# A change to a kernel

A Trainium2 kernel in raw Bass. Each change is traced through the code before it is run; then its result is given, and at the end why.

## The inputs

From the reference program:

~~~python
D_MODEL = 1024
BATCH = 1
SEQ = 256
DEPTH = 2
DEC_BATCH = 8
DEC_SEQ = 1
PAST_LEN = 2048
PAGE_SIZE = 128
POOL_WIDTH = D_MODEL // 2
POOL_WINDOWS = (2, 4, 8, 16)
N_POOL_GROUPS = len(POOL_WINDOWS)
POOL_GROUP = POOL_WIDTH // N_POOL_GROUPS
POOL_STATE = max(POOL_WINDOWS) - 1
SSM_WIDTH = D_MODEL // 2
SSM_GROUP = 16
N_SSM_GROUPS = SSM_WIDTH // SSM_GROUP
SSM_STATE = 64
DT_MIN = 1e-3
DT_MAX = 1e-1
IN_WIDTH = POOL_WIDTH + SSM_WIDTH + 2 * D_MODEL
D_FF = 11 * D_MODEL // 4
N_EXPERTS = 8
TOP_K = 2
D_FF_EXPERT = 7 * D_MODEL // 2
N_DENSE = (DEPTH + 1) // 2
N_MOE = DEPTH // 2
ALPHA = (2.0 * DEPTH) ** 0.25
BETA = (8.0 * DEPTH) ** -0.25
LN_EPS = 1e-5
kernel_name = "hybrid_pool_s5_deepnorm_moe_step"
~~~

The reference program's inputs, by name, type and shape:

~~~text
x_prompt: float32 [1, 256, 1024]
x_sample: float32 [8, 1, 1024]
state_pool: float32 [2, 8, 15, 512]
state_ssm_re: float32 [2, 8, 32, 64]
state_ssm_im: float32 [2, 8, 32, 64]
ln1_g: float32 [2, 1024]
ln1_b: float32 [2, 1024]
w_in: float32 [2, 1024, 3072]
b_in: float32 [2, 3072]
w_pool: float32 [2, 4, 128, 128]
pool_scale: float32 [2, 512]
lambda_re: float32 [2, 32, 64]
lambda_im: float32 [2, 32, 64]
log_dt: float32 [2, 32]
b_re: float32 [2, 32, 64, 16]
b_im: float32 [2, 32, 64, 16]
c_re: float32 [2, 32, 16, 64]
c_im: float32 [2, 32, 16, 64]
d_skip: float32 [2, 32, 16]
w_glu: float32 [2, 512, 512]
b_glu: float32 [2, 512]
w_proj_a: float32 [2, 512, 1024]
w_proj_b: float32 [2, 512, 1024]
w_out: float32 [2, 1024, 1024]
ln2_g: float32 [2, 1024]
ln2_b: float32 [2, 1024]
w_ffn_gate: float32 [1, 1024, 2816]
w_ffn_up: float32 [1, 1024, 2816]
w_ffn_down: float32 [1, 2816, 1024]
w_router: float32 [1, 1024, 8]
b_router: float32 [1, 8]
w_moe_gate: float32 [1, 8, 1024, 3584]
w_moe_up: float32 [1, 8, 1024, 3584]
w_moe_down: float32 [1, 8, 3584, 1024]
~~~

## The kernel

This version passes the check below. Parts that the changes do not touch are left out, as marked.

~~~python
import math
from contextlib import ExitStack
import concourse.bass as bass
from concourse import mybir
F32 = mybir.dt.float32
F32R = mybir.dt.float32r
I32 = mybir.dt.int32
ALU = mybir.AluOpType
ACT = mybir.ActivationFunctionType
AX = mybir.AxisListType
P = 128
D = 1024
KD = D // P
SEQ = 256
NDEC = 8
T = SEQ + NDEC
TILES = ((0, P), (P, P), (2 * P, NDEC))
DEPTH = 2
CHUNK = 8
NCH = SEQ // CHUNK
UC = NCH + NDEC
# ... lines 22 to 26 left out
NG = 32
# ... lines 28 to 32 left out
NFT = FF // P
NE = 8
FE = 7 * D // 2
FCH = 512
NFC = FE // FCH
ALPHA = (2.0 * DEPTH) ** 0.25
# ... lines 39 to 45 left out
NBANK = 8
MAXPASS = 3 * NE
# ... lines 48 to 54 left out
        for key, at in [(("ub", l), PW), (("ua", l), 0)] + [(("gate", l, n), PW + SW + 512 * n) for n in range(4)]:
# ... lines 56 to 75 left out
for _f in range(NFC + 1):
# ... lines 77 to 81 left out
def psum_plan():
    tiles = [(("x", k), "ad"[k % 2]) for k in range(KD)]
# ... lines 84 to 86 left out
    for l in range(DEPTH):
# ... lines 88 to 98 left out
        tiles += [(("pa", l, m), "d") for m in range(KD)]
        tiles += [(("y", l, i), "ad"[i % 2]) for i in range(NG // 4)]
        tiles += [(("yt", l, k), "a") for k in range(4)] + [(("ytd", l), "a"), (("state", l), "a"), (("stated", l), "a")]
        tiles += [(("glu", l, m), "a") for m in range(4)]
        tiles += [(("pb", l, m), "d") for m in range(KD)] + [(("out", l, m), "d") for m in range(KD)]
        tiles += [(("mean", l, 0), "d"), (("var", l, 0), "d")]
        if l == 0:
            for f in range(NFT):
                tiles += [(("fg", f), "a"), (("fu", f), "d")]
                if f == 3:
                    tiles += [(("ct", 1, r), "d") for r in range(2)]
# ... lines 110 to 116 stand in the diff
        self.keys = [k for k, _ in tiles]
        self.filled = {k: i + 1 for i, (k, _) in enumerate(tiles)}
        count = {"a": 0, "d": 0}
        self.emptied = {}
        for k, owner in tiles:
            count[owner] += 1
# ... lines 123 to 143 stand in the diff
            return ctx.enter_context(nc.sbuf_tensor(name, shape, dt))
        def sem(name):
            return ctx.enter_context(nc.semaphore(name))
# ... lines 147 to 153 stand in the diff
        colD = sb("colD", [P, 8])
        dskT = sb("dskT", [GC, DEPTH * NG])
        tiny = sb("tiny", [P, 20, DEPTH * NQ])
        powv = sb("powv", [P, 2, NQ, CHUNK])
        scr = sb("scr", [P, 2, NQ * NCH // 2])
        ident = sb("ident", [P, P])
        tri = sb("tri", [P, P])
        ones = sb("ones", [P, P])
        avg = sb("avg", [P, P])
        iota = sb("iota", [P, P])
        pmask = sb("pmask", [NDEC * PSTATE, 4, NDEC])
# ... lines 165 to 173 left out
        npass_i = sb("npass_i", [1, 1], I32)
# ... lines 175 to 177 left out
        with ExitStack() as early:
            def sb_early(name, shape):
                return early.enter_context(nc.sbuf_tensor(name, shape, F32))
# ... lines 181 to 195 left out
        xg_hi = sb("xg_hi", [P, KD, P], F32R)
        xg_lo = sb("xg_lo", [P, KD, P], F32R)
# ... lines 198 to 203 left out
        hT = wide_t[:, 0:NFT, :]
# ... lines 205 to 219 left out
        def block3(a, x, y, z=None):
            if z is None:
                return part(a, "p (x y) -> p x y", x=x, of=(x, y))
            return part(a, "p (x y z) -> p x y z", x=x, y=y, of=(x, y, z))
        toep = block3(0, NG, P)
        w1T = [block3(4096 + 2048 * r, NQ, P) for r in range(2)]
        vmat = [block3(8192 + 2304 * r, NQ, NPOW, GC) for r in range(2)]
        w1n = [block3(WORK + 2048 * r, NQ, CHUNK, GC) for r in range(2)]
        kern = block3(WORK, NG, P)
        utok = block3(WORK, NG, CHUNK, GC)
        ytok = block3(WORK, CHUNK, NG, GC)
        ucol = block3(WORK + 4096, NG, UC)
        sprev = [block3(WORK + 4096 + NG * UC + NQ * UC * r, NQ, UC) for r in range(2)]
        turned = [r_all[:, 4 * T + 512 * r:4 * T + 512 * r + 512].rearrange("p (q c) -> p q c", q=NQ) for r in range(2)]
        mixed = [wide[:, 20 * T + 512 * r:20 * T + 512 * r + 512].rearrange("p (q c) -> p q c", q=NQ) for r in range(2)]
# ... lines 235 to 258 stand in the diff
        dsk = r_all[0:DEPTH * NG, 3 * P:3 * P + GC]
        iota_i = r_all[:, 4 * P:5 * P].bitcast(I32)
        rows = [spool[0:PSTATE, :], rows_d[:, :]]
        bank = [ctx.enter_context(nc.psum_tensor(f"bank{i}", [P, 512], F32)) for i in range(NBANK)]
        landed = [sem(f"weights_landed{i}") for i in range(RING)]
        used = sem("weights_used")
        filled = sem("tiles_filled")
        emptied = {"a": sem("tiles_emptied_by_act"), "d": sem("tiles_emptied_by_dve")}
        x_in, prm_in, cols_in, layer_in, router_in, lnb_in, stored = map(
            sem, ("x_in", "params_in", "columns_in", "layer_in", "router_in", "lnb_in", "stored"))
        pool_step, dve_step = sem("gpsimd_step"), sem("dve_step")
        const_ready, prm_rows, prm_ready = sem("constants_ready"), sem("prm_rows_ready"), sem("params_transposed")
        exp_arg, exp_ready, trig_arg, trig_ready = map(sem, ("exp_arg", "exp_ready", "trig_arg", "trig_ready"))
        vmat_ready, w1n_ready = sem("vmat_ready"), sem("w1n_ready")
        kern_ready, toep_zero, toep_ready, utok_zero = map(sem, ("kern_ready", "toep_zero", "toep_ready", "utok_zero"))
        udec_ready = sem("udec_ready")
        gelu_arg, gelu_tanh, y_ready, ob_ready, m_ready = map(
            sem, ("gelu_arg", "gelu_tanh", "y_ready", "ob_ready", "merged_ready"))
        centred, squared, std_ready, norm_ready, x_next = map(
            sem, ("centred", "squared", "std_ready", "norm_ready", "x_next"))
        rows_out, states_out = sem("rows_out"), sem("states_out")
        sel_ready, rexp_arg, rexp_ready, npass_ready = map(
# ... lines 281 to 287 stand in the diff
            return bank[tiles.bank[key]]
        def wait_emptied(eng, key):
# ... lines 290 to 296 stand in the diff
            eng.wait_ge(emptied[owner],
                        i * per_pass.count[owner] + (tiles.count[owner] + n - back * per_pass.count[owner]))
        def landed_slot(eng, s, i):
            at = n_plan + s
            eng.wait_ge(landed[at % RING], i * (16 * PER_PASS // RING) + 16 * (at // RING + 1))
# ... lines 302 to 304 left out
        def load_columns(eng, which, signal):
            for at, name, n in which:
                src = w[name].rearrange("l n -> (l n)").rearrange("(r n) -> r n", n=P)[0:n, :]
                eng.dma_start(cols[at:at + n, :], src).then_inc(signal, 16)
        LAYER_DMAS = 10
        def all_passes(eng):
            eng.wait_ge(npass_ready, 1)
            return eng.Fori(0, eng.value_load(npass_i[0:1, 0:1], min_val=NE, max_val=MAXPASS))
        block = ctx.enter_context(nc.Block())
        @block.sync
        def _(sp):
# ... lines 316 to 345 left out
            sp.wait_ge(npass_ready, 1)
            npass = sp.value_load(npass_i[0:1, 0:1], min_val=NE, max_val=MAXPASS)
# ... lines 348 to 352 left out
        def _(pool):
            n_step = 0
            def step(ins):
                nonlocal n_step
                n_step += 1
                ins.then_inc(pool_step, 1)
                pool.wait_ge(pool_step, n_step)
            def ready(ins):
# ... lines 361 to 373 left out
            pool.memset(utok[NCH:UC, :, :, :], 0.0).then_inc(utok_zero, 1)
# ... lines 375 to 395 left out
            for l in range(DEPTH):
                pool.dma_start(pool_s[l, :, 0:PSTATE - 1, :].rearrange("b r n -> b (r n)"),
                               w["state_pool"][l, :, 1:PSTATE, :].rearrange("b r n -> b (r n)")).then_inc(stored, 16)
                if l == 1:
                    toeplitz(l)
                    pool.wait_ge(toep_ready, 16 * CHUNK * 2)
                    pool.memset(utok[NCH:UC, :, :, :], 0.0).then_inc(utok_zero, 1)
# ... lines 403 to 408 left out
                for r, (one, dec) in enumerate(((re_p, re_s), (im_p, im_s))):
                    pool.dma_start(one[l].rearrange("a g p -> (a g p)").rearrange("(q n) -> q n", n=P),
                                   srow_p[:, r, :]).then_inc(states_out, 16)
                    pool.dma_start(dec[l].rearrange("b g p -> (b g p)").rearrange("(q n) -> q n", n=P),
# ... lines 413 to 418 stand in the diff
                pool.wait_ge(y_out, h + 1)
                if m == P:
                    for jl in range(4):
                        pool.dma_start(y_prompt[0].rearrange("(c j) n -> j c n", j=CHUNK)[4 * h + jl],
                                       acc[32 * jl:32 * jl + 32, h, :]).then_inc(stored, 16)
                        n_stored += 1
                else:
                    pool.dma_start(y_sample.rearrange("b o n -> (b o) n"), acc[0:m, h, :]).then_inc(stored, 16)
# ... lines 427 to 431 left out
        def _(act):
# ... lines 433 to 450 left out
            for k in range(0, KD, 2):
                act.activation(xT[:, k, :], tile_in(act, ("x", k))[:, 0:T], ACT.Copy).then_inc(emptied["a"], 1)
# ... lines 453 to 459 left out
            act.activation(tiny[:, 7, :], tiny[:, 5, :], ACT.Sin, bias=consts[:, 1:2], scale=-1.0).then_inc(trig_ready, 1)
            def transposed_w1(l):
                for r in range(2):
                    for i in range(4):
                        act.activation(w1T[r][:, 4 * i:4 * i + 4, :],
                                       tile_in(act, ("w1t", l, r, i))[:, :].rearrange("p (q n) -> p q n", q=4),
                                       ACT.Copy).then_inc(emptied["a"], 1)
            def mixer(l):
                act.wait_ge(prm_ready, 3)
                for m in range(4):
                    ps = tile_in(act, ("ua", l, m))
                    bias = colT[:, C_BIN + 24 * l + m:C_BIN + 24 * l + m + 1]
                    act.activation(udec[:, m, :], ps[:, SEQ:T], ACT.Identity, bias=bias).then_inc(udec_ready, 1)
# ... lines 473 to 475 left out
                for i in range(3):
                    a, b = 12 * i, min(12 * i + 12, NG)
                    act.activation(ucol[:, a:b, :],
                                   tile_in(act, ("ut", l, i))[:, 0:(b - a) * UC].rearrange("p (g c) -> p g c", c=UC),
                                   ACT.Copy).then_inc(emptied["a"], 1)
# ... lines 481 to 483 left out
                for r in range(2):
                    act.activation(sprev[r][:, :, NCH:UC],
                                   tile_in(act, ("h0", l, r))[:, 0:P].rearrange("p (b q) -> p q b", q=NQ),
                                   ACT.Copy).then_inc(emptied["a"], 1)
                for s in range(2):
                    n = (PSTATE, NDEC)[s]
                    act.activation(rows[s], tile_in(act, ("rows", l, s))[0:n, :], ACT.Copy).then_inc(emptied["a"], 1)
                if l == 0:
                    transposed_w1(l)
                for g in range(4):
                    act.activation(oaT[:, g, :], tile_in(act, ("mix", l, g))[:, 0:T], ACT.Copy,
                                   scale=colD[:, 4 * l + g:4 * l + g + 1]).then_inc(emptied["a"], 1)
                for i in range(0, NG // 4, 2):
                    to = ytok.rearrange("p j (q h) c -> p h j q c", h=2)[0:UC, 0, :, 2 * i:2 * i + 4, :]
                    act.activation(to,
                                   tile_in(act, ("y", l, i))[0:UC, :].rearrange("p (g j c) -> p j g c", g=4, j=CHUNK),
                                   ACT.Copy).then_inc(emptied["a"], 1)
                for k in range(4):
                    ps = tile_in(act, ("yt", l, k))
                    act.activation(yT[:, k, 0:SEQ], ps[:, 0:SEQ], ACT.Copy, scale=0.5)
                    act.activation(gel[:, k, 0:SEQ], ps[:, 0:SEQ], ACT.Square, scale=math.sqrt(0.044715)).then_inc(emptied["a"], 1)
                ps = tile_in(act, ("ytd", l))[:, 0:4 * NDEC].rearrange("p (k b) -> p k b", k=4)
                act.activation(yT[:, :, SEQ:T], ps, ACT.Copy, scale=0.5)
                act.activation(gel[:, :, SEQ:T], ps, ACT.Square, scale=math.sqrt(0.044715)).then_inc(emptied["a"], 1)
                if l == 1:
                    act.wait_ge(states_out, 16 * 4)
                act.activation(srow_p[:, :, :], tile_in(act, ("state", l))[0:NQ, 0:2 * P]
                               .rearrange("p (r n) -> p r n", r=2), ACT.Copy).then_inc(emptied["a"], 1)
                act.activation(srow[:, :, :], tile_in(act, ("stated", l))[:, 0:2 * P]
                               .rearrange("p (r n) -> p r n", r=2), ACT.Copy).then_inc(emptied["a"], 1)
# ... lines 514 to 536 left out
            def dense_ffn():
                act.wait_ge(rows_out, 16 * 2)
                load_layer(1)
                for f in range(NFT):
                    if f >= 2:
                        wait_emptied(act, ("fu", f - 2))
                    act.activation(silu_f[:, f % 2, :], tile_in(act, ("fg", f))[:, 0:T], ACT.Silu)\
                        .then_inc(emptied["a"], 1)
                transposed_w1(1)
            mixer(0)
            layer_norm(0, 0)
            dense_ffn()
# ... lines 549 to 570 stand in the diff
                    act.wait_ge(used, i * PER_PASS + (n_plan + s - PAIRS + 1))
                    act.activation(w_hi[s % PAIRS][:, :], ring_slot[:, :], ACT.Copy).then_inc(w_hi_ready, 1)
                def hidden_hi(f):
                    g = (f - 2) % NFC
                    act.wait_ge(used, i * PER_PASS + (n_plan + PASS_SLOTS.index(("down", g, 1)) + 1
                                                      - (PER_PASS if f < 2 else 0)))
                    act.activation(hidT_hi[f % 2][:, :, :], pass_tile_in(act, ("hT", f), i)[:, :]
# ... lines 578 to 583 stand in the diff
                    if (what, h) == ("gate", 1):
# ... lines 585 to 602 stand in the diff
        def _(dve):
            n_step = 0
            def step(ins):
                nonlocal n_step
                n_step += 1
                ins.then_inc(dve_step, 1)
                dve.wait_ge(dve_step, n_step)
            def tt(out, a, b, op):
                return dve.tensor_tensor(out, a, b, op)
# ... lines 612 to 642 left out
            for k in range(1, KD, 2):
                dve.tensor_copy(xT[:, k, :], tile_in(dve, ("x", k))[:, 0:T]).then_inc(emptied["d"], 1)
# ... lines 645 to 739 left out
            def s5_outputs(l):
                c_wait = tiles.emptied[("ct", l, 1)][1]
# ... lines 742 to 747 left out
            def kernel_rows(l):
# ... lines 749 to 756 left out
                wait_emptied(dve, ("kern", l, NG // 4 - 1))
                tt(kern[0:GC, :, 0:GC], kern[0:GC, :, 0:GC], skip, ALU.add).then_inc(kern_ready, 1)
            def pooling(l):
# ... lines 760 to 774 left out
                for g, wd in enumerate(WINDOWS):
# ... lines 776 to 782 left out
                    ins = dve.scalar_tensor_tensor(out=poolT[:, g, SEQ:T], in0=pdec[:, g, :], scalar=1.0 / wd,
# ... lines 784 to 897 left out
            def dense_ffn():
                for f in range(NFT):
                    wait_emptied(dve, ("fg", f))
                    tt(hT[:, f, :], silu_f[:, f % 2, :], tile_in(dve, ("fu", f))[:, 0:T], ALU.mult)\
# ... lines 902 to 907 left out
                        s5_outputs(1)
                    if f == 14:
                        s5_inputs(1)
                kernel_rows(1)
# ... lines 912 to 917 stand in the diff
                ins.then_inc(ready, 1)
            def routing():
                (LG, EQ, SC, BEST, SECOND, SEL, GATE, POS, WAY) = route
                (M1, M2, DIFF, EX, DEN, W1, W2, MX) = small3[0], small3[1], small3[2], small3[3], small3[4], small3[5], \
                    small3[6], small3[7]
                def over_e(v):
                    return v.unsqueeze(2).to_broadcast([P, 3, NE])
                dve.tensor_copy(logit_rows[0:NE, :], tile_in(dve, ("logit",))[0:NE, 0:T]).then_inc(emptied["d"], 1)
# ... lines 926 to 929 left out
                ps = tile_in(dve, ("logits",))
                tt(LG[:, 0:2, :], ps[:, 0:2 * NE].rearrange("p (h e) -> p h e", e=NE),
                   brt[:, :].unsqueeze(1).to_broadcast([P, 2, NE]), ALU.add)
                tt(LG[0:NDEC, 2, :], ps[0:NDEC, 2 * NE:3 * NE], brt[0:NDEC, :], ALU.add).then_inc(emptied["d"], 1)
                wait_emptied(dve, ("logits",))
                for m, one in ((M1, BEST), (M2, SECOND)):
# ... lines 936 to 938 left out
                    step(dve.tensor_reduce(MX, SC, AX.X, ALU.max))
                    step(tt(one, SC, over_e(MX), ALU.is_equal))
                    if one is BEST:
                        step(dve.scalar_tensor_tensor(out=LG, in0=BEST, scalar=-3.0e38, in1=LG, op0=ALU.mult, op1=ALU.add))
                tt(SEL, BEST, SECOND, ALU.add).then_inc(sel_ready, 1)
                tt(DIFF, M2, M1, ALU.subtract).then_inc(rexp_arg, 1)
                dve.memset(pos_of, -1.0)
                dve.memset(gate_of, 0.0)
                dve.memset(POS, 0.0)
                step(dve.memset(sel_of, 0.0))
# ... lines 949 to 954 stand in the diff
                dve.tensor_reduce(MX[:, 0:1], ps[:, 3 * NE:4 * NE], AX.X, ALU.max).then_inc(emptied["d"], 1)
                wait_emptied(dve, ("pos",))
                for c, at in enumerate(rounds):
                    ins = dve.tensor_scalar(pos_of[:, :, at], POS, float(-P * c), None, ALU.add)
                step(ins)
                slots(pick, sel_of, 0, pick_ready)
                step(dve.tensor_scalar(DEN[:, 0:1], MX[:, 0:1], float(P), float(NE), ALU.is_gt, ALU.mult))
                step(dve.tensor_scalar(DEN[:, 1:2], MX[:, 0:1], float(2 * P), float(NE), ALU.is_gt, ALU.mult))
                step(tt(DEN[:, 0:1], DEN[:, 0:1], DEN[:, 1:2], ALU.add))
                dve.tensor_scalar(npass_i[0:1, 0:1], DEN[0:1, 0:1], float(NE), None, ALU.add).then_inc(npass_ready, 1)
                dve.wait_ge(npass_ready, 1)
                dve.wait_ge(rexp_ready, 1)
                step(dve.tensor_scalar(DEN, EX, 1.0, None, ALU.add))
                step(dve.reciprocal(W1, DEN))
                step(tt(W2, EX, W1, ALU.mult))
                tt(BEST, BEST, over_e(W1), ALU.mult)
# ... lines 971 to 984 stand in the diff
                    m = TILES[h][1]
                    part_ = acc[0:m, h, 512 * half:512 * half + 512]
                    tt(part_, part_, pass_tile_in(dve, ("scatter", s), i)[0:m, :], ALU.add).then_inc(emptied["d"], 1)
            def one_pass(i):
                def hidden_lo(f):
                    dve.wait_ge(hidT_hi_ready, i * NFC + (f + 1))
                    tt(hidT_lo[f % 2][:, :, :], pass_tile_in(dve, ("hT", f), i)[:, :]
                       .rearrange("p (f s) -> p f s", f=4), hidT_hi[f % 2][:, :, :], ALU.subtract)\
                        .then_inc(emptied["d"], 1)
                for s in range(PER_PASS):
# ... lines 995 to 1005 stand in the diff
                    if (what, h) == ("gate", 1) and f > 0:
                        hidden_lo(f - 1)
                    if (what, h) == ("up", 1):
                        wait_pass_emptied(dve, ("g", f), i)
# ... lines 1010 to 1026 stand in the diff
                    step(ins)
                    step(dve.bn_aggr(mv[0:m, h, :], stats[0:m, h, :]))
                dve.tensor_scalar(VAR, mv[:, :, 1], EPS, None, ALU.add).then_inc(fvar_ready, 1)
                dve.wait_ge(fstd_ready, 1)
                step(dve.reciprocal(Y, STD))
                rsqrt(Y, None, VAR, TMP)
                dve.wait_ge(lnb_in, 32)
                for h, (_, m) in enumerate(TILES):
                    row = acc[0:m, h, :]
                    step(dve.tensor_scalar(row, row, mv[0:m, h, 0:1], Y[0:m, h:h + 1], ALU.subtract, ALU.mult))
                    step(tt(row, row, lnb[0:m, 0, :], ALU.mult))
                    tt(row, row, lnb[0:m, 1, :], ALU.add).then_inc(y_out, 1)
            angles()
            s5_tables(0)
            mixer(0)
# ... lines 1042 to 1055 stand in the diff
            def mm(out, lhsT, rhs, start, stop, signal=None):
                ins = pe.matmul(out, lhsT, rhs, start=start, stop=stop, skip_group_check=True)
                if signal is not None:
                    ins.then_inc(signal, 1)
                elif owed[0]:
                    ins.then_inc(used, 1)
                    owed[0] = 0
                return ins
            def turn_over(out, in_, n, signal=None, at=0):
                ins = pe.transpose(out, in_, ident[at:at + n, at:at + n])
                if signal is not None:
# ... lines 1067 to 1070 left out
            def claim(key):
                i = tiles.filled[key] - 1
                if i >= NBANK:
                    wait_emptied(pe, tiles.keys[i - NBANK])
                return bank[tiles.bank[key]]
            def slot(key):
                i = slot_of[key]
                _, _, k, n = plan[i]
# ... lines 1079 to 1136 left out
            def mixer(l):
# ... lines 1138 to 1203 left out
                for i in range(NG // 4):
                    ps = claim(("y", l, i))
                    half = i % 2
# ... lines 1207 to 1214 left out
                wait_emptied(pe, ("y", l, NG // 4 - 2))
                wait_emptied(pe, ("y", l, NG // 4 - 1))
# ... lines 1217 to 1241 left out
            def keep_warm(key, n):
                wait_emptied(pe, key)
                for _ in range(n):
                    mm(bank[tiles.bank[key]][:, 0:P], ident[:, :], ident[:, :], True, True)
# ... lines 1246 to 1305 left out
            for i in range(6):
                h, half = i // 2, i % 2
                at, m = TILES[h]
                ps = claim(("xtok", i))
                for kk in range(4):
                    turn_over(ps[0:m, P * kk:P * kk + P], xT[:, 4 * half + kk, at:at + m], P, filled if kk == 3 else None)
            pe.wait_ge(sel_ready, 1)
            pe.wait_ge(const_ready, 11)
            ps = claim(("pos",))
            for h in range(4):
                m = TILES[h][1] if h < 3 else P
                for hh in range(min(h + 1, 3)):
                    mk = TILES[hh][1]
                    mat = tri if hh == h else ones
                    mm(ps[0:m, NE * h:NE * h + NE], mat[0:mk, 0:m], route[5][0:mk, hh, :], hh == 0, hh == min(h, 2),
                       filled if h == 3 and hh == 2 else None)
# ... lines 1322 to 1338 stand in the diff
                at = same.index(key)
                wait_pass_emptied(pe, same[at - 1], i, back=int(at == 0))
                return bank[b]
            def split_slot(what, f, h, i):
                s = PASS_SLOTS.index((what, f, h))
                pe.wait_ge(w_lo_ready, i * PER_PASS + (s + 1))
                k = 2 if what == "down" else 4
                return [v[s % PAIRS][:, :].rearrange("p (k n) -> p k n", k=k) for v in (w_hi, w_lo)]
            def mm_split(out, x, wt, start, stop, signal, ends_slot):
                mm(out, x[0], wt[0], start, False)
                mm(out, x[0], wt[1], False, False)
                mm(out, x[1], wt[0], False, stop, through(signal) if ends_slot else signal)
# ... lines 1351 to 1361 stand in the diff
                    ps = claim_in_pass((name, f), i)
                    for h in range(2):
                        wt = split_slot(what, f, h, i)
                        for kk in range(4):
                            k = 4 * h + kk
                            mm_split(ps[:, :], (xg_hi[:, k, :], xg_lo[:, k, :]), (wt[0][:, kk, :], wt[1][:, kk, :]),
                                     k == 0, k == KD - 1, filled if k == KD - 1 else None, kk == 3)
                def hidden_transposed(f):
                    wait_pass_emptied(pe, ("u", f), i)
                    ps = claim_in_pass(("hT", f), i)
                    for n in range(4):
                        turn_over(ps[:, P * n:P * n + P], hid_e[f % 2][:, P * n:P * n + P], P, filled if n == 3 else None)
                def down(f):
                    if f == 0:
                        for n in range(2):
                            claim_in_pass(("ye", n), i)
                    wait_pass_emptied(pe, ("hT", f), i)
                    steps = [(h, kk, n) for h in range(2) for kk in range(2) for n in range(2)]
                    if f == NFC - 1:
                        steps = [(h, kk, n) for n in range(2) for h in range(2) for kk in range(2)]
                    wt = [None, None]
                    for h, kk, n in steps:
                        if wt[h] is None:
                            wt[h] = split_slot("down", f, h, i)
                        k = 2 * h + kk
                        end = f == NFC - 1 and k == 3
# ... lines 1388 to 1418 stand in the diff
def kernel(**inputs):
    import numpy as _np
    import concourse.bacc as _bacc
    from concourse.bass_utils import run_bass_kernel_spmd as _run
# ... lines 1423 to 1432 left out
~~~

## The check

Each version is built for the chip and then run in the instruction-level simulator with its race detector on. The run must end, and the outputs must be finite and agree with the reference within bounds. A version can fail by a data race, a semaphore race, a deadlock, NaN or inf, wrong values, a read of memory that it has not written, or a refusal by the build. The simulator fills memory that was never written with NaN and refuses most reads of bytes that still belong to an earlier tile.

## Change 1, to the kernel above

~~~diff
--- before.py
+++ after.py
@@ -110,7 +110,6 @@
             tiles += s5_matrices(1)
             tiles += [(("down", m), "d") for m in range(KD)] + [(("mean", l, 1), "d"), (("var", l, 1), "d")]
     tiles += [(("logit",), "d"), (("logits",), "d")] + [(("xtok", i), "a") for i in range(6)] + [(("pos",), "d")]
-    tiles += [(("gather0", 0), "d"), (("gather0", 1), "d")]
     return tiles
 class Tiles:
     def __init__(self, tiles):
@@ -123,21 +122,35 @@
             self.emptied[k] = (owner, count[owner])
         self.count = count
         self.bank = {k: i % NBANK for i, k in enumerate(self.keys)}
-PASS_TILES = [(("scatter", _s), "d", (7, 6, 4, 5)[_s % 4]) for _s in range(6)]
-for _f in range(NFC):
-    PASS_TILES += [(("g", _f), "a", 2 * (_f % 2)),
-                   (("hT", _f - 1), "d", 6 + (_f - 1) % 2) if _f > 0 else (("spread",), "a", 7),
+PASS_TILES = [(("g", 0), "a", 0)]
+PASS_TILES += [(("scatter", _s), "d", (7, 6, 4, 5, 2, 3)[_s]) for _s in range(6)]
+PASS_TILES += [(("u", 0), "d", 1), (("spread",), "d", 7)]
+for _f in range(1, NFC):
+    PASS_TILES += [(("g", _f), "a", 2 * (_f % 2)), (("hT", _f - 1), "d", 6 + (_f - 1) % 2),
                    (("u", _f), "d", 2 * (_f % 2) + 1)]
-PASS_TILES += [(("hT", NFC - 1), "d", 6 + (NFC - 1) % 2), (("gather", 0), "d", 2), (("gather", 1), "d", 3)]
-PASS_TILES += [(("ye", 0), "a", 4), (("ye", 1), "d", 5)]
+PASS_TILES += [(("hT", NFC - 1), "d", 6 + (NFC - 1) % 2)]
+CARRIED = [(("gather", 0), "d", 2), (("gather", 1), "d", 3), (("ye", 0), "d", 4), (("ye", 1), "d", 5)]
+class PassTiles:
+    def __init__(self):
+        order = PASS_TILES + CARRIED
+        self.keys = [k for k, _, _ in order]
+        self.bank = {k: b for k, _, b in order}
+        self.filled = {k: i + 1 for i, k in enumerate(self.keys)}
+        self.count = {"a": 0, "d": len(CARRIED)}
+        self.emptied = {}
+        for k, owner, _ in PASS_TILES:
+            self.count[owner] += 1
+            self.emptied[k] = (owner, self.count[owner])
+        for i, (k, owner, _) in enumerate(CARRIED):
+            self.emptied[k] = (owner, self.count[owner] + i + 1)
 def trunk_kernel(nc, w, outs):
     y_prompt, y_sample, pool_p, re_p, im_p, pool_s, re_s, im_s = outs
     plan = weight_plan(w)
     n_plan = len(plan)
     slot_of = {key: i for i, (key, _, _, _) in enumerate(plan)}
     tiles = Tiles(psum_plan())
-    per_pass = Tiles([(k, owner) for k, owner, _ in PASS_TILES])
-    pass_bank = {k: b for k, _, b in PASS_TILES}
+    per_pass = PassTiles()
+    pass_bank = per_pass.bank
     assert PER_PASS % RING == 0
     with ExitStack() as ctx:
         def sb(name, shape, dt=F32):
@@ -147,7 +160,17 @@
         ring = [sb(f"weights{i}", [P, SLOT]) for i in range(RING)]
         WORK = 8 * 1024 + 2 * NQ * NPOW * GC
         prod_size = NQ * NPOW * GC
-        ssm = sb("ssm", [P, WORK + 4096 + 2 * NG * UC])
+        SSM = WORK + 4096 + 2 * NG * UC
+        with ExitStack() as shared:
+            ssm = shared.enter_context(nc.sbuf_tensor("ssm", [P, SSM], F32))
+        xtok_hi = sb("xtok_hi", [P, 3, D], F32R)
+        xtok_lo = sb("xtok_lo", [P, 3, D], F32R)
+        y_hi = sb("y_hi", [P, D], F32R)
+        y_lo = sb("y_lo", [P, D], F32R)
+        pick = sb("pick", [P, 3, P], F32R)
+        spread = sb("spread", [P, 3 * P], F32R)
+        ROUTER = 2 * 3 * D + 2 * D + 2 * 3 * P
+        sb("rest_of_ssm", [P, SSM - ROUTER])
         prmT = sb("prmT", [P, 96])
         colT = sb("colT", [P, C_END])
         colH = sb("colH", [P, C_END])
@@ -235,24 +258,22 @@
         gel = block3(WORK + 4096, 4, T)
         std4 = block3(WORK + 4096, 4, T)
         silu_f = block3(WORK + 4096 + 4 * T, 2, T)
-        xtok = block3(0, 3, D)
-        acc = block3(3072, 3, D)
-        silu_e = [ssm[:, 7168 + 512 * i:7680 + 512 * i] for i in range(2)]
-        hid_e = [ssm[:, 8192 + 512 * i:8704 + 512 * i] for i in range(2)]
-        y_e = ssm[:, 10240:11264]
-        pick = block3(11264, 3, P)
-        pickg = block3(11648, 3, P)
-        logit_rows = ssm[:, 16000:16000 + T]
-        spread = ssm[:, 12032:12032 + T]
+        acc = block3(8960, 3, D)
+        silu_e = [ssm[:, 12032 + 512 * i:12544 + 512 * i] for i in range(2)]
+        hid_e = [ssm[:, 13056 + 512 * i:13568 + 512 * i] for i in range(2)]
+        pickg = block3(14080, 3, P)
+        lnb = block3(14464, 2, D)
         NR = MAXPASS + 1
-        pos_of = block3(12800, 3, NR)
-        sel_of = block3(12900, 3, NR)
-        gate_of = block3(13000, 3, NR)
-        lnb = block3(13312, 2, D)
-        route = [block3(15400 + 24 * i, 3, NE) for i in range(9)]
-        small3 = [ssm[:, 15700 + 4 * i:15703 + 4 * i] for i in range(16)]
-        stats = block3(15800, 3, 12)
-        mv = block3(15840, 3, 2)
+        pos_of = block3(17960, 3, NR)
+        sel_of = block3(18040, 3, NR)
+        gate_of = block3(18120, 3, NR)
+        route = [block3(18200 + 24 * i, 3, NE) for i in range(9)]
+        small3 = [ssm[:, 18420 + 4 * i:18423 + 4 * i] for i in range(16)]
+        stats = block3(18500, 3, 12)
+        mv = block3(18540, 3, 2)
+        gslot = ssm[:, 18560:18561]
+        logit_rows = ssm[:, 18600:18600 + T]
+        assert 8960 == ROUTER
         prm = r_all[0:96, 0:P]
         dtrow = r_all[0:96, P:P + 2]
         cols = r_all[0:C_END, 2 * P:3 * P]
@@ -281,7 +302,10 @@
             sem, ("sel_ready", "router_exp_arg", "router_exp_ready", "npass_ready"))
         pick_ready, pickg_ready = sem("pick_ready"), sem("pickg_ready")
         w_hi_ready, w_lo_ready = sem("w_hi_ready"), sem("w_lo_ready")
-        xg_hi_ready, hidT_hi_ready, scatter_zero = map(sem, ("xg_hi_ready", "hidT_hi_ready", "scatter_zero"))
+        xg_hi_ready, hidT_hi_ready = map(sem, ("xg_hi_ready", "hidT_hi_ready"))
+        router_zero, gslot_zero = map(sem, ("router_tiles_zero", "gslot_zero"))
+        xtok_hi_ready, xtok_lo_ready, xtok_lo_of_pool, y_hi_ready, spread_ready = map(
+            sem, ("xtok_hi_ready", "xtok_lo_ready", "xtok_lo_of_pool", "y_hi_ready", "spread_ready"))
         fvar_ready, fstd_ready, y_out = sem("final_var"), sem("final_std"), sem("final_y")
         def tile_in(eng, key):
             eng.wait_ge(filled, tiles.filled[key])
@@ -290,7 +314,11 @@
             owner, n = tiles.emptied[key]
             eng.wait_ge(emptied[owner], n)
         def pass_tile_in(eng, key, i):
-            eng.wait_ge(filled, i * len(per_pass.keys) + (len(tiles.keys) + per_pass.filled[key]))
+            eng.wait_ge(filled, i * len(per_pass.keys) + (len(tiles.keys) + len(CARRIED) + per_pass.filled[key]))
+            return bank[pass_bank[key]]
+        def carried_tile_in(eng, key, i):
+            eng.wait_ge(filled, i * len(per_pass.keys)
+                        + (len(tiles.keys) + len(CARRIED) + per_pass.filled[key] - len(per_pass.keys)))
             return bank[pass_bank[key]]
         def wait_pass_emptied(eng, key, i, back=0):
             owner, n = per_pass.emptied[key]
@@ -413,6 +441,19 @@
                                    srow[:, r, :]).then_inc(states_out, 16)
                 n_stored += 1
             pool.wait_ge(x_next, 3 * KD)
+            pool.memset(xtok_hi[:, 2, :].bitcast(F32), 0.0).then_inc(router_zero, 1)
+            pool.memset(xtok_lo[:, 2, :].bitcast(F32), 0.0).then_inc(router_zero, 1)
+            pool.memset(pick[:, 2, :].bitcast(F32), 0.0).then_inc(router_zero, 1)
+            pool.memset(spread[:, :].bitcast(F32), 0.0).then_inc(router_zero, 1)
+            pool.memset(y_hi[:, :].bitcast(F32), 0.0).then_inc(router_zero, 1)
+            pool.memset(y_lo[:, :].bitcast(F32), 0.0).then_inc(router_zero, 1)
+            pool.wait_ge(router_zero, 6)
+            for i in range(3, 6):
+                h, half = i // 2, i % 2
+                m, at = TILES[h][1], slice(512 * half, 512 * half + 512)
+                pool.wait_ge(emptied["a"], tiles.count["a"] - 6 + (i - 2))
+                pool.tensor_tensor(xtok_lo[0:m, h, at], acc[0:m, h, at], xtok_hi[0:m, h, at], ALU.subtract)\
+                    .then_inc(xtok_lo_of_pool, 1)
             for i, name in enumerate(("ln2_g", "ln2_b")):
                 pool.dma_start(lnb[:, i, :], w[name][DEPTH - 1].partition_broadcast(P)).then_inc(lnb_in, 16)
             for h, (_, m) in enumerate(TILES):
@@ -549,22 +590,34 @@
             layer_norm(0, 1)
             mixer(1)
             layer_norm(1, 0)
-            for i in range(6):
+            def token_rows(i):
                 h, half = i // 2, i % 2
                 m = TILES[h][1]
-                ps, at = tile_in(act, ("xtok", i)), slice(512 * half, 512 * half + 512)
-                act.activation(xtok[0:m, h, at], ps[0:m, :], ACT.Copy).then_inc(emptied["a"], 1)
+                return slice(0, m), h, slice(512 * half, 512 * half + 512), tile_in(act, ("xtok", i))[0:m, :]
+            act.wait_ge(router_zero, 1)
+            for i in range(6):
+                p, h, at, ps = token_rows(i)
+                act.activation(xtok_hi[p, h, at], ps, ACT.Copy).then_inc(xtok_hi_ready, 1)
+                if i >= 3:
+                    act.activation(acc[p, h, at], ps, ACT.Copy).then_inc(emptied["a"], 1)
+            act.wait_ge(xtok_lo_ready, 3)
+            for i in range(3):
+                p, h, at, ps = token_rows(i)
+                act.activation(acc[p, h, at], ps, ACT.Copy).then_inc(emptied["a"], 1)
             act.wait_ge(rexp_arg, 1)
             act.activation(small3[3], small3[2], ACT.Exp).then_inc(rexp_ready, 1)
-            wait_emptied(act, ("xtok", 5))
-            for h, (_, m) in enumerate(TILES):
-                act.activation(acc[0:m, h, :], xtok[0:m, h, :], ACT.Copy)
-            def gathered_hi(ps, n):
-                act.activation(xg_hi[:, 4 * n:4 * n + 4, :], ps[:, :].rearrange("p (k s) -> p k s", k=4), ACT.Copy)\
-                    .then_inc(xg_hi_ready, 1)
             act.wait_ge(rows_out, 16 * 2 * DEPTH)
-            for n in range(2):
-                gathered_hi(tile_in(act, ("gather0", n)), n)
+            def gathered_hi(i):
+                for n in range(2):
+                    ps = carried_tile_in(act, ("gather", n), i)
+                    act.activation(xg_hi[:, 4 * n:4 * n + 4, :], ps[:, :].rearrange("p (k s) -> p k s", k=4), ACT.Copy)\
+                        .then_inc(xg_hi_ready, 1)
+            def output_hi(i):
+                for n in range(2):
+                    if n == 0:
+                        act.wait_ge(gslot_zero, 1)
+                    act.activation(y_hi[:, 512 * n:512 * n + 512], carried_tile_in(act, ("ye", n), i)[:, :], ACT.Copy,
+                                   scale=gslot).then_inc(y_hi_ready, 1)
             def one_pass(i):
                 def weights_hi(s):
                     ring_slot = landed_slot(act, s, i)
@@ -578,6 +631,10 @@
                                    .rearrange("p (f s) -> p f s", f=4), ACT.Copy).then_inc(hidT_hi_ready, 1)
                 for s, (what, f, h) in enumerate(PASS_SLOTS):
                     weights_hi(s)
+                    if s == 0:
+                        gathered_hi(i)
+                    if s == 1:
+                        output_hi(i)
                     if s < 2:
                         continue
                     what, f, h = PASS_SLOTS[s - 2]
@@ -585,18 +642,17 @@
                         wait_pass_emptied(act, ("u", (f - 2) % NFC), i, back=int(f < 2))
                         act.activation(silu_e[f % 2], pass_tile_in(act, ("g", f), i)[:, :], ACT.Silu)\
                             .then_inc(emptied["a"], 1)
-                        if f == 0:
-                            act.activation(spread, pass_tile_in(act, ("spread",), i)[:, 0:T], ACT.Copy)\
-                                .then_inc(emptied["a"], 1)
-                        else:
+                        if f > 0:
                             hidden_hi(f - 1)
+                    if (what, f, h) == ("up", 0, 1):
+                        act.activation(spread[:, 0:T], pass_tile_in(act, ("spread",), i)[:, 0:T], ACT.Sign)\
+                            .then_inc(spread_ready, 1)
                 hidden_hi(NFC - 1)
-                for n in range(2):
-                    gathered_hi(pass_tile_in(act, ("gather", n), i), n)
-                act.activation(y_e[:, 0:512], pass_tile_in(act, ("ye", 0), i)[:, :], ACT.Copy, scale=1.0 / ALPHA)\
-                    .then_inc(emptied["a"], 1)
-            with all_passes(act) as i:
+            act.wait_ge(npass_ready, 1)
+            npass = act.value_load(npass_i[0:1, 0:1], min_val=NE, max_val=MAXPASS)
+            with act.Fori(0, npass) as i:
                 one_pass(i)
+            output_hi(npass)
             act.wait_ge(fvar_ready, 1)
             act.activation(small3[11], small3[10], ACT.Sqrt).then_inc(fstd_ready, 1)
         @block.vector
@@ -912,6 +968,8 @@
                 residual(("down",), 1.0 / ALPHA)
                 layer_norm(0, 1)
             def slots(out, weight, i, ready):
+                if ready is pick_ready:
+                    dve.wait_ge(router_zero, 3)
                 for h, (_, m) in enumerate(TILES):
                     ins = dve.tensor_scalar(out[0:m, h, :], iota[0:m, :], pos_of[0:m, h, bass.ds(i, 1)],
                                             weight[0:m, h, bass.ds(i, 1)], ALU.is_equal, ALU.mult)
@@ -949,6 +1007,12 @@
                 rounds = [slice(NE * c, NE * c + NE) for c in range(3)]
                 for at in rounds:
                     dve.tensor_copy(sel_of[:, :, at], SEL)
+                for i in range(3):
+                    h, half = i // 2, i % 2
+                    m, at = TILES[h][1], slice(512 * half, 512 * half + 512)
+                    dve.wait_ge(xtok_hi_ready, i + 1)
+                    tt(xtok_lo[0:m, h, at], tile_in(dve, ("xtok", i))[0:m, :], xtok_hi[0:m, h, at], ALU.subtract)\
+                        .then_inc(xtok_lo_ready, 1)
                 ps = tile_in(dve, ("pos",))
                 dve.tensor_copy(POS[:, 0:2, :], ps[:, 0:2 * NE].rearrange("p (h e) -> p h e", e=NE))
                 dve.tensor_copy(POS[0:NDEC, 2, :], ps[0:NDEC, 2 * NE:3 * NE])
@@ -971,14 +1035,21 @@
                 step(tt(SECOND, SECOND, over_e(W2), ALU.mult))
                 step(tt(GATE, BEST, SECOND, ALU.add))
                 for at in rounds:
-                    dve.tensor_copy(gate_of[:, :, at], GATE)
-                dve.memset(spread, 0.0)
-                dve.memset(y_e, 0.0).then_inc(scatter_zero, 1)
-            def gathered_lo(ps, n, count):
-                dve.wait_ge(xg_hi_ready, count)
-                at = slice(4 * n, 4 * n + 4)
-                tt(xg_lo[:, at, :], ps[:, :].rearrange("p (k s) -> p k s", k=4), xg_hi[:, at, :], ALU.subtract)\
-                    .then_inc(emptied["d"], 1)
+                    dve.tensor_scalar(gate_of[:, :, at], GATE, 1.0 / ALPHA, None, ALU.mult)
+                dve.memset(gslot, 0.0).then_inc(gslot_zero, 1)
+                dve.wait_ge(gslot_zero, 1)
+            def gathered_lo(i):
+                for n in range(2):
+                    dve.wait_ge(xg_hi_ready, i * 2 + (n + 1))
+                    at = slice(4 * n, 4 * n + 4)
+                    tt(xg_lo[:, at, :], carried_tile_in(dve, ("gather", n), i)[:, :].rearrange("p (k s) -> p k s", k=4),
+                       xg_hi[:, at, :], ALU.subtract).then_inc(emptied["d"], 1)
+            def output_lo(i):
+                for n in range(2):
+                    at = slice(512 * n, 512 * n + 512)
+                    dve.wait_ge(y_hi_ready, i * 2 + (n + 1))
+                    dve.scalar_tensor_tensor(out=y_lo[:, at], in0=carried_tile_in(dve, ("ye", n), i)[:, :], scalar=gslot,
+                                             in1=y_hi[:, at], op0=ALU.mult, op1=ALU.subtract).then_inc(emptied["d"], 1)
             def scattered(i, steps):
                 for s in steps:
                     h, half = s % 3, s // 3
@@ -995,11 +1066,16 @@
                     dve.wait_ge(w_hi_ready, i * PER_PASS + (s + 1))
                     tt(w_lo[s % PAIRS][:, :], ring[(n_plan + s) % RING][:, :], w_hi[s % PAIRS][:, :], ALU.subtract)\
                         .then_inc(w_lo_ready, 1)
-                    if s < 3:
-                        scattered(i, (2 * s, 2 * s + 1))
+                    if s == 0:
+                        gathered_lo(i)
                     if s == 1:
+                        output_lo(i)
                         wait_pass_emptied(dve, ("spread",), i, back=1)
                         slots(pickg, gate_of, i, pickg_ready)
+                    if s == 3:
+                        scattered(i, (0, 1))
+                    if s == 4:
+                        scattered(i, (2, 3, 4, 5))
                     if s < 2:
                         continue
                     what, f, h = PASS_SLOTS[s - 2]
@@ -1010,17 +1086,16 @@
                         wait_pass_emptied(dve, ("hT", (f - 2) % NFC), i, back=int(f < 2))
                         tt(hid_e[f % 2], silu_e[f % 2], pass_tile_in(dve, ("u", f), i)[:, :], ALU.mult)\
                             .then_inc(emptied["d"], 1)
+                        if f == 0:
+                            dve.wait_ge(spread_ready, i + 1)
+                            dve.tensor_reduce(gslot, pass_tile_in(dve, ("spread",), i)[:, 0:T], AX.X, ALU.max)\
+                                .then_inc(emptied["d"], 1)
                         if f == 2:
                             slots(pick, sel_of, i + 1, pick_ready)
                 hidden_lo(NFC - 1)
-                for n in range(2):
-                    gathered_lo(pass_tile_in(dve, ("gather", n), i), n, i * 2 + (n + 3))
-                dve.tensor_scalar(y_e[:, 512:1024], pass_tile_in(dve, ("ye", 1), i)[:, :], 1.0 / ALPHA, None, ALU.mult)\
-                    .then_inc(emptied["d"], 1)
             def final_norm(n_done):
                 VAR, STD, Y, TMP = small3[10], small3[11], small3[12], small3[13]
                 dve.wait_ge(emptied["d"], n_done)
-                step(dve.memset(mv, 1.0))
                 for h, (_, m) in enumerate(TILES):
                     for half in range(2):
                         ins = dve.bn_stats(stats[0:m, h, 6 * half:6 * half + 6], acc[0:m, h, 512 * half:512 * half + 512])
@@ -1042,14 +1117,15 @@
             dense_ffn()
             mixer(1)
             routing()
-            gathered_lo(tile_in(dve, ("gather0", 0)), 0, 1)
-            gathered_lo(tile_in(dve, ("gather0", 1)), 1, 2)
             dve.wait_ge(npass_ready, 1)
             npass = dve.value_load(npass_i[0:1, 0:1], min_val=NE, max_val=MAXPASS)
             with dve.Fori(0, npass) as i:
                 one_pass(i)
+            dve.memset(mv[:, :, 0], 1.0).then_inc(emptied["d"], 1)
+            dve.memset(mv[:, :, 1], 1.0).then_inc(emptied["d"], 1)
+            output_lo(npass)
             scattered(npass, range(6))
-            final_norm(npass * per_pass.count["d"] + (tiles.count["d"] + 6))
+            final_norm(npass * per_pass.count["d"] + (tiles.count["d"] + len(CARRIED) + 6))
         @block.tensor
         def _(pe):
             owed = [0]
@@ -1322,17 +1398,22 @@
             def gather_tile(ps, n):
                 for kk in range(4):
                     k = 4 * n + kk
-                    for h, (_, m) in enumerate(TILES):
-                        mm(ps[:, P * kk:P * kk + P], xtok[0:m, h, P * k:P * k + P], pick[0:m, h, :],
-                           h == 0, h == 2, filled if kk == 3 and h == 2 else None)
-            keep_warm(("xtok", 5), 8)
+                    for h in range(3):
+                        for x in (xtok_hi, xtok_lo):
+                            mm(ps[:, P * kk:P * kk + P], x[:, h, P * k:P * k + P], pick[:, h, :],
+                               h == 0 and x is xtok_hi, h == 2 and x is xtok_lo,
+                               filled if kk == 3 and h == 2 and x is xtok_lo else None)
+            keep_warm(("logits",), 8)
+            for owner in "ad":
+                pe.wait_ge(emptied[owner], tiles.count[owner])
+            pe.wait_ge(router_zero, 6)
+            pe.wait_ge(xtok_lo_ready, 3)
+            pe.wait_ge(xtok_lo_of_pool, 3)
             pe.wait_ge(pick_ready, 1)
             for n in range(2):
-                gather_tile(claim(("gather0", n)), n)
-            keep_warm(("xtok", 5), 10)
-            for owner in "ad":
-                pe.wait_ge(emptied[owner], tiles.count[owner])
-            pe.wait_ge(scatter_zero, 1)
+                gather_tile(bank[pass_bank[("gather", n)]], n)
+            for n in range(2):
+                mm(bank[pass_bank[("ye", n)]][:, :], spread[:, 0:P], y_hi[:, 512 * n:512 * n + 512], True, True, filled)
             def claim_in_pass(key, i):
                 b = pass_bank[key]
                 same = [k for k in per_pass.keys if pass_bank[k] == b]
@@ -1351,11 +1432,12 @@
             def scatter(i):
                 for s in range(6):
                     h, half = s % 3, s // 3
-                    at, m = TILES[h]
                     if h == 0:
                         wait_pass_emptied(pe, ("ye", half), i, back=1)
                     ps = claim_in_pass(("scatter", s), i)
-                    mm(ps[0:m, :], spread[:, at:at + m], y_e[:, 512 * half:512 * half + 512], True, True, filled)
+                    for y in (y_hi, y_lo):
+                        mm(ps[:, :], spread[:, P * h:P * h + P], y[:, 512 * half:512 * half + 512], y is y_hi, y is y_lo,
+                           filled if y is y_lo else None)
             def one_pass(i):
                 def products(name, f):
                     what = {"g": "gate", "u": "up"}[name]
@@ -1388,31 +1470,33 @@
                         mm_split(bank[4 + n][:, :], (hidT_hi[f % 2][:, k, :], hidT_lo[f % 2][:, k, :]),
                                  [v[:, kk, 512 * n:512 * n + 512] for v in wt[h]], f == 0 and k == 0, end,
                                  filled if end else None, kk == 1 and n == 1)
-                scatter(i)
                 wait_pass_emptied(pe, ("gather", 1), i, back=1)
                 for f in range(NFC):
                     products("g", f)
+                    if f == 0:
+                        scatter(i)
+                    else:
+                        hidden_transposed(f - 1)
+                    products("u", f)
                     if f == 0:
                         pe.wait_ge(pickg_ready, i + 1)
                         ps = claim_in_pass(("spread",), i)
                         for h, (at, m) in enumerate(TILES):
                             turn_over(ps[:, at:at + m], pickg[0:m, h, :], m, filled if h == 2 else None)
                     else:
-                        hidden_transposed(f - 1)
-                    products("u", f)
-                    if f > 0:
                         down(f - 1)
                 hidden_transposed(NFC - 1)
                 pe.wait_ge(pick_ready, i + 2)
                 for n in range(2):
                     gather_tile(claim_in_pass(("gather", n), i), n)
                 down(NFC - 1)
-                mm(bank[pass_bank[("scatter", 0)]][0:1, 0:1], ident[0:1, 0:1], ident[0:1, 0:1], True, True)
+                mm(bank[pass_bank[("scatter", 0)]][:, 0:2], spread[:, 0:P], pick[:, 0, 0:2], True, True)
                 assert not owed[0]
             pe.wait_ge(npass_ready, 1)
             npass = pe.value_load(npass_i[0:1, 0:1], min_val=NE, max_val=MAXPASS)
             with pe.Fori(0, npass) as i:
                 one_pass(i)
+            mm(bank[pass_bank[("g", 0)]][:, 0:2], spread[:, 0:P], pick[:, 0, 0:2], True, True, filled)
             scatter(npass)
 _OUTS = [(1, SEQ, D), (NDEC, 1, D), (DEPTH, 1, PSTATE, PW), (DEPTH, 1, NG, NS), (DEPTH, 1, NG, NS),
          (DEPTH, NDEC, PSTATE, PW), (DEPTH, NDEC, NG, NS), (DEPTH, NDEC, NG, NS)]
~~~

### Trace

1. Hunks in order.
- Plan: `gather0` tiles dropped. Pass tiles reordered, with four `CARRIED` tiles on banks 2, 3, 4, 5, counted by `PassTiles`.
- Memory: `ssm` freed and overlaid by `xtok_hi/lo`, `y_hi/lo`, `pick`, `spread`, `rest_of_ssm`. Router views moved.
- Semaphores: `router_zero`, `gslot_zero`, `xtok_hi_ready`, `xtok_lo_ready`, `xtok_lo_of_pool`, `y_hi_ready`, `spread_ready` added; `scatter_zero` gone.
- Pool: six memsets, three subtractions.
- Act: hi rows, acc, `gathered_hi`, `output_hi`, `Sign`.
- DVE: lo rows, `gathered_lo`, `output_lo`, `gslot`, later `scattered`, `mv` memsets.
- PE: F32R gather, zero `ye` tiles, scatter after g0, the owed-paying matmul at the pass end on new operands, and a `filled` matmul before the last scatter.

2. Layout. `vmat` steps 2304 per part, so WORK = 8192 + 4608 = 12800. UC = 40, so SSM = 12800 + 4096 + 2560 = 19456 words. The new tensors take 3072+3072+1024+1024+384+384 = 8960, and `assert 8960 == ROUTER` holds. Views: acc 8960-12032, silu_e to 13056, hid_e to 14080, pickg to 14464, lnb to 16512. `std4` covers 16896-17952; pos_of 17960-18035, sel_of to 18115, gate_of to 18195, route 18200-18416, small3 to 18484, stats to 18536, mv to 18546, gslot 18560, logit_rows to 18864. Nothing overlaps, and the total footprint stays the same.

3. Is anything old still read when Pool clears parts of words 0-8960? `pool.wait_ge(x_next, 3 * KD)` precedes the memsets. The third norm depends on mixer(1), the last user of toep, w1T and vmat. Ordered.

4. Unwritten rows: gather now contracts all 128 partitions for h = 2, where only 8 rows carry tokens. Pool zeroes `xtok_hi[:, 2, :]`, `xtok_lo[:, 2, :]` and `pick[:, 2, :]`. Act waits router_zero 1 before overwriting, DVE waits 3 before pick, Pool waits 6 before its own subtraction, and PE waits 6. The three thresholds match memset order 1, 2, 3. `spread[:, 264:384]` is cleared too, and h = 2 scatter reads columns 256-384.

5. Token rows. Act writes hi 0..5, with acc copies for 3, 4, 5, and these raise emptied["a"] to count-5, -4, -3. Pool waits count - 6 + (i-2) = count-5, -4, -3: equal. Act then waits `xtok_lo_ready` 3 and does 0..2. DVE reads bank xtok i after `xtok_hi_ready` i+1, and Act returns to the banks of xtok 0..2 only after DVE is done, so no two engines share a bank. Does the swapped release order hurt a claim? Only `pos` follows, and it waits eight keys back, on `logit`. PE later waits for both full counts.

6. Could the prologue cycle? DVE reaches the lo rows after `sel_ready`, before `rexp_ready`. Act needs those rows before Exp. PE fills xtok before waiting `sel_ready`. The chain is acyclic. `keep_warm(("logits",), 8)` touches a bank whose reader has released it and pays any owed increment.

7. Filled counts. Let N be trunk keys and L the pass keys. The prologue adds gather, gather, ye, ye: N+1..N+4. `carried_tile_in` at i = 0 gives N+4+(L-3)-L = N+1. In a pass PE fills g0, scatter0..5, u0, spread, g1, hT0, u1, ..., g6, hT5, u6, hT6, gather0-1, ye0-1. That is exactly `order`.

8. Emptied["d"] from a pass base: gathered_lo 1-2, output_lo 3-4, scattered 5-10, u0 11, spread 12, hT0 13, u1 14. PassTiles starts its d count at 4, so scatter0 is 5; carried ones with back=1 are 1..4. Agreed.

9. Banks. Bank 7 has scatter0, spread, hT1, hT3, hT5; 6 has scatter1 and even hT; 4 has scatter2, ye0; 5 has scatter3, ye1; 2 has scatter4, g1, g3, g5, gather0; 3 has scatter5, u1, u3, u5, gather1. Each claim waits the predecessor. In spread, Act reads with Sign, then DVE waits `spread_ready` i+1: no collision. The pass-end matmul hits bank 7 after hT5 was emptied, which down(5) awaited.

10. Deadlock at the pass head. Act: weights 0, gathered_hi, weights 1, output_hi. DVE: w_lo 0, gathered_lo, w_lo 1, output_lo, pickg, then w_lo 2, w_lo 3 before `scattered(i, (0, 1))`. PE: g0 needs slots 0-1, scatter needs ye released (base+3, 4) and gathers released (1, 2), none of which needs a scattered add. u0 needs slots 2-3, already split. The spread claim needs scatter0, released at s = 3; g1 needs scatter4, released at s = 4. Slot 1's owed increment falls on scatter's first unsignalled matmul, which needs only output_lo. PAIRS is left out; with two pairs, weights 4 needs slot 2, consumed by u0. It moves.

11. The `gslot` hazard. Written by DVE after spread of pass i, read by Act in output_hi(i+1). That read waits for a carried ye, filled after PE waited hT releases later than count 12. The next overwrite follows output_lo, which waited for y_hi. The first use is covered by `gslot_zero`. Does spread survive until its scatter? Pass i+1 scatters before the new spread tile fills, and Sign waits on that fill.

12. Values. Spread becomes sign(gate), 1 or 0; gslot is the row maximum, the slot's one gate divided by ALPHA. y_hi + y_lo is gslot·ye, so the sum equals the former product. At i = 0 everything added is zero. Selection 0/1 is exact in F32R, and xtok and y are split in two parts.

13. Epilogue. PE's filled matmul into bank 0 stands for g0; its old reader finished before hT6. The `mv` memsets stand for the two gather releases, output_lo gives 3-4, scattered 5-10; final_norm waits count + 4 + 6. Act's `output_hi(npass)` supplies y_hi. Pick index npass is at most 24, inside NR = 25.

14. Legality. Pool touches SBUF only. DVE's PSUM instructions have one PSUM tensor each. Presumably, Sign is a filler function in every table set. The memsets write F32R tensors through a `bitcast(F32)` view; the Trainium skill does not say whether a builder check minds that, so this stays a small build risk.

15. Weighing: no race, miscount or cycle was found. The riskiest access is gslot and spread crossing the loop edge, closed by `carried_tile_in(act, ("ye", n), i)` and the spread fill following `scatter(i)`. The forecast is a pass, with residual doubt on the F32 view of F32R memory and on left-out lines.

Verdict before the run: it passes the check (chance of passing: 80 in 100).

### Result

The version passed the check. It also gave the right result on a Trainium2 chip.

## Why change 1 passed

A near version deadlocked:

~~~text
DeadlockException: Deadlock detected!
simulate(): machine quiescent with 7 timeline(s) still parked — deadlock:
  The program has branches, so an instruction said to be still to come may never run.
  Core 0: DVE is stuck at I-3737 (TensorTensor, kernel.py:667): tiles_filled (Sem107) is 540 and must be >= 541. Everything found on this core that adds to it has run; PE I-7725 (Matmult, kernel.py:1133) is the last in program order.
  Core 0: PE is stuck at I-7735 (EventSemaphore, just after kernel.py:1133): barrier_Pool_Activation_PE_DVE_SP_release (Sem97) is 0 and must be >= 1. PL I-7742 (EventSemaphore) would add 4, but comes 13 instructions after I-1249, where PL is stuck.
[cut]
~~~

From that version to this one:

~~~diff
--- before.py
+++ after.py
@@ -1497,4 +1497,5 @@
             with pe.Fori(0, npass) as i:
                 one_pass(i)
+            mm(bank[pass_bank[("g", 0)]][:, 0:2], spread[:, 0:P], pick[:, 0, 0:2], True, True, filled)
             scatter(npass)
 _OUTS = [(1, SEQ, D), (NDEC, 1, D), (DEPTH, 1, PSTATE, PW), (DEPTH, 1, NG, NS), (DEPTH, 1, NG, NS),
~~~

`PassTiles` numbers the fills in PE order. In `PASS_TILES`, `("g", 0)` now stands first and the six scatter tiles take places 2 to 7. `pass_tile_in` adds these places to the pass base, also for the epilogue call `scattered(npass, range(6))`. There PE runs no g0 product, only `scatter(npass)`, which gives six fills.

The line `mm(bank[pass_bank[("g", 0)]][:, 0:2], spread[:, 0:P], pick[:, 0, 0:2], True, True, filled)` supplies the missing first fill. Without it each scatter wait is met only one tile later, and the last can never be met. The message shows this: DVE's TensorTensor has `tiles_filled` at 540 and needs 541, and everything that adds to it has run. If the base is B, the wait for `("scatter", 5)` is B + 7 = 541, so B = 534 and six fills give 540. The message does not name the tile; scatter 5 is inferred from these counts. PE sitting at the barrier is a consequence.

The rule comes from the code: an epilogue that reuses per-pass counts must supply every earlier increment of the pass on the counts that it waits for. On the emptied side, two `mv` memsets stand for the gather releases, then two from `output_lo` and six from `scattered` give the 10 that `final_norm` awaits. The stand-in writes bank 0, whose last tile `("g", 6)` was read before u6 was emptied, which `hidden_transposed(6)` awaits.

The trace in hindsight. The forecast was right. Step 13 decided it: "filled matmul into bank 0 stands for g0", resting on steps 7 and 8, whose counts recount correctly.
False: step 2, "small3 to 18484": the last view is 18480:18483, so it ends at 18483; still no overlap.
Step 4, "three thresholds match memset order 1, 2, 3": the waits on `router_zero` are 1, 3, 6 and 6, none for 2.
Unsupported rather than shown false is step 14, "Sign is a filler function in every table set": the Trainium skill, "ScalarE: Activation LUTs", names relu, copy, identity and abs as such, not sign; it says the back end inserts the loads.
The build accepted the `bitcast(F32)` memsets, which closes that doubt. Step 10 rested on `PAIRS` and `through`, both left out.

To carry over. When tiles are reordered in a loop whose waits are counted per pass, recount the epilogue that reuses these counts but runs only part of a pass: every increment numbered before its tiles, on a count that it waits for, needs a stand-in, for fills and for releases.
